# A change to a kernel

A Trainium2 kernel in raw Bass. Each change is traced through the code before it is run; then its result is given, and at the end why.

## The inputs

From the reference program:

~~~python
D_MODEL = 1024
BATCH = 1
SEQ = 2048
DEPTH = 1
DEC_BATCH = 8
DEC_SEQ = 8
PAST_LEN = 8192
PAGE_SIZE = 128
N_HEADS = 8
N_KV_HEADS = 2
HEAD_DIM = 64
GQA_GROUP = N_HEADS // N_KV_HEADS
N_IDX_HEADS = 8
D_IDX = 64
TOPK_MAX = 256
HGRN_HEADS = 4
HGRN_DK = 128
HGRN_DV = 128
HGRN_CHUNK = 64
NUM_BUCKETS = 32
MAX_EXACT = 16
MAX_DISTANCE = 128
ATTN_WIDTH = N_HEADS * HEAD_DIM
HGRN_WIDTH = HGRN_HEADS * HGRN_DV
MIX_WIDTH = ATTN_WIDTH + HGRN_WIDTH
D_FF = 4 * D_MODEL
QUERY_BLOCK = 128
EPS = 1e-6
kernel_name = "hymba_dsa_hgrn2_sandwich_step"
_drawn_inputs = setup_inputs
def setup_inputs(seed: int = 0) -> dict:
    key = jax.random.key(seed)
    ks = jax.random.split(key, 24)
    n_pages = PAST_LEN // PAGE_SIZE
    used = DEC_BATCH * n_pages
    n_phys = used + max(1, used // 4)
    proj = sum(_split_sizes())
    def nrm(k, shape, scale=1.0):
        return jax.random.normal(k, shape, dtype=jnp.float32) * scale
    def gain(k, shape):
        return 1.0 + nrm(k, shape, 0.02)
    page_table = jax.random.permutation(ks[0], n_phys)[:used].reshape(DEC_BATCH, n_pages).astype(jnp.int32)
    return {
        "x_prompt": nrm(ks[1], (BATCH, SEQ, D_MODEL)),
        "x_sample": nrm(ks[2], (DEC_BATCH, DEC_SEQ, D_MODEL)),
        "cache_k": nrm(ks[3], (DEPTH, n_phys, PAGE_SIZE, N_KV_HEADS, HEAD_DIM)),
        "cache_v": nrm(ks[4], (DEPTH, n_phys, PAGE_SIZE, N_KV_HEADS, HEAD_DIM)),
        "cache_idx_k": nrm(ks[5], (DEPTH, n_phys, PAGE_SIZE, D_IDX)),
        "state_hgrn": nrm(ks[6], (DEPTH, DEC_BATCH, HGRN_HEADS, HGRN_DK, HGRN_DV), 0.5),
        "page_table": page_table,
        "rel_bias": nrm(ks[7], (NUM_BUCKETS, N_HEADS), 0.5),
        "hgrn_lb_logits": nrm(ks[8], (DEPTH + 1, HGRN_HEADS * HGRN_DK)),
        "norm_pre_mix": gain(ks[9], (DEPTH, D_MODEL)),
        "norm_post_mix": gain(ks[10], (DEPTH, D_MODEL)),
        "norm_pre_mlp": gain(ks[11], (DEPTH, D_MODEL)),
        "norm_post_mlp": gain(ks[12], (DEPTH, D_MODEL)),
        "w_in": nrm(ks[13], (DEPTH, D_MODEL, proj), D_MODEL ** -0.5),
        "w_out": nrm(ks[14], (DEPTH, MIX_WIDTH, D_MODEL), MIX_WIDTH ** -0.5),
        "hgrn_out_norm": gain(ks[15], (DEPTH, HGRN_WIDTH)),
        "w_up": nrm(ks[16], (DEPTH, D_MODEL, D_FF), D_MODEL ** -0.5),
        "w_down": nrm(ks[17], (DEPTH, D_FF, D_MODEL), D_FF ** -0.5),
    }
def setup_inputs(seed=0):
    import zlib
    import numpy as np
    out = dict(_drawn_inputs(seed))
    spreads = {}
    factors = {'norm_post_mix': 10.737,
     'norm_pre_mlp': 37.81,
     'norm_post_mlp': 61.421,
     'hgrn_out_norm': 10.901,
     'rel_bias': 3.639,
     'cache_k': 3.232}
    for name, (base, spread) in spreads.items():
        noise = np.random.default_rng([zlib.crc32(name.encode()), seed]).standard_normal(out[name].shape)
        drawn = base * np.exp(spread * noise) if base else spread * noise
        out[name] = __import__('jax').numpy.asarray(drawn.astype(out[name].dtype))
    for name, factor in factors.items():
        out[name] = (out[name] * factor).astype(out[name].dtype)
    return out
~~~

## The kernel

This version passes the check below. Parts that the changes do not touch are left out, as marked.

~~~python
import math
from contextlib import ExitStack
import numpy as np
import concourse.bass as bass
from concourse import mybir
F32 = mybir.dt.float32
F32R = mybir.dt.float32r
BF16 = mybir.dt.bfloat16
I32 = mybir.dt.int32
ALU = mybir.AluOpType
ACT = mybir.ActivationFunctionType
AX = mybir.AxisListType
D = 1024
T = 2048
NS, TS = 8, 8
TA = T + NS * TS
P = 128
KD = D // P
HEADS, KVH, DH = 8, 2, 64
GROUP = HEADS // KVH
IH, DI = 8, 64
# ... lines 22 to 28 left out
C_Q, C_K, C_V, C_QI, C_KI, C_WI, C_RQ, C_RF, C_RI, C_RG, PROJ = np.cumsum(
# ... lines 30 to 34 left out
LEVELS = 7
LEAST_K = 1e-37
ST = 512
NST = T // ST
class Chain:
    def __init__(self, eng, sem, base=0):
        self.eng, self.sem, self.base, self.n = eng, sem, base, 0
# ... lines 42 to 45 left out
def memory(nc, ctx):
    def sb(name, shape, dt=F32):
        return ctx.enter_context(nc.sbuf_tensor(name, shape, dt))
    def ps(name, shape, dt=F32):
        return ctx.enter_context(nc.psum_tensor(name, shape, dt))
    def sem(name):
        return nc.alloc_semaphore(name)
    return sb, ps, sem
def own_semaphores(nc, stage, *args):
    with nc.cleanup_on_exit():
        stage(nc, *args)
def projections(nc, io, sc):
    RAW = 3
    CW = 2 * ST
    KV = 328
# ... lines 61 to 67 left out
    with ExitStack() as ctx:
        sb, ps, sem = memory(nc, ctx)
# ... lines 70 to 73 left out
        ident = sb("identA", [P, P])
# ... lines 75 to 103 left out
        kv_rdy, g_mul, exf_done, q_rdy, rq_rdy, qi_rdy, v_rdy = (sem(f"a_{n}") for n in ("kv", "gmul", "exf", "q", "rq", "qi", "v"))
# ... lines 105 to 135 left out
        with nc.Block() as block:
            @block.sync
            def _(sp):
                cols = io["w_in"][0].rearrange("(k p) c -> p k c", p=P)
                def load(g):
                    b, kind, kk = g % RAW, KINDS[g % PER // 4], g % 4
                    own = slice(2 * kk, 2 * kk + 2)
                    if kind == "kv":
                        dst = raw[:, b, 0:2 * KV].rearrange("p (k c) -> p k c", k=2)
                        sp.dma_start(dst[:, :, 0:256], cols[:, own, C_K:C_K + 256]).then_inc(w_in[b], 16)
                        sp.dma_start(dst[:, :, 256:KV], cols[:, own, C_KI:C_KI + 72]).then_inc(w_in[b], 16)
                    elif kind == "q":
                        dst = raw[:, b, :].rearrange("p (k c n d) -> p k n c d", k=2, c=GROUP, n=KVH)
# ... lines 149 to 152 left out
                    else:
                        c0 = {"rq": C_RQ, "rf": C_RF, "qi": C_QI, "ri": C_RI, "rg": C_RG}[kind]
# ... lines 155 to 162 left out
                def store(i, p):
                    tok = slice(i * ST, (i + 1) * ST)
                    def rows(t):
# ... lines 166 to 221 left out
                sp.dma_start(gain[:, :], io["norm_pre_mix"].rearrange("o (k p) -> p (o k)", p=P),
                             allow_slow_non_contiguous=True).then_inc(gain_in, 16)
                for g in range(1, RAW):
                    load(g)
                sp.dma_start(lbl[:, :, :], io["hgrn_lb_logits"].rearrange("n (h p) -> p n h", p=P),
                             allow_slow_non_contiguous=True).then_inc(const_rdy, 16)
# ... lines 228 to 258 left out
            def _(act):
# ... lines 260 to 305 left out
                def sample(p):
                    def rows(kind, b, n):
# ... lines 308 to 387 left out
            def _(dve):
# ... lines 389 to 403 left out
                def rows(i):
# ... lines 405 to 555 left out
            def _(pe):
# ... lines 557 to 590 left out
                for i in range(NST):
                    h = aT[:, i % 2, :, :, :]
                    for p in range(PER):
# ... lines 594 to 598 left out
                        for n in range(4):
# ... lines 600 to 604 left out
                            for k2 in range(2):
                                k = 2 * kk + k2
                                first, last = k == 0, k == KD - 1
# ... lines 608 to 621 left out
                        if p in (5, 6):
                            c0 = 0 if p == 5 else 256
# ... lines 624 to 636 left out
                        if i == END - 1 and p == 18:
                            pe.wait_ge(hs_rdy, 1)
                            for k in range(KD):
                                pe.transpose(acc[:, 7, k * SR:(k + 1) * SR], xs[:, k * P:(k + 1) * P], ident[0:SR, 0:SR]).then_inc(turned_s, 1)
# ... lines 641 to 650 left out
                        if i == END and p in (13, 17, 21, 25):
                            n = (p - 13) // 4
                            b = (0, 1, 0, 1)[n]
                            pe.wait_ge(zrow_rdy, n + 1)
                            for c in range(RH):
# ... lines 656 to 662 stand in the diff
    SUBS = 2 * (LEVELS - 1)
    with ExitStack() as ctx:
        sb, ps, sem = memory(nc, ctx)
        qt, kt, bt = (sb(n, [P, 2, RH, P]) for n in ("r_q", "r_k", "r_b"))
        vt, gt = sb("r_v", [P, 2, RH, P]), sb("r_g", [P, 2, RH, P])
        ident = sb("identR", [P, P])
        lmask = sb("level_masks", [P, SLOTS, P], I32)
# ... lines 670 to 679 left out
        S = sb("state", [P, RH, P])
# ... lines 681 to 691 left out
        x_rdy, lv_done, cp_done = sem("r_x"), sem("r_lv"), sem("r_cp")
        qe_rdy, kd_rdy, kdT_done, kdn_rdy = sem("r_qe"), sem("r_kd"), sem("r_kdT"), sem("r_kdn")
# ... lines 694 to 701 stand in the diff
                body(par, 0, par)
            with eng.Fori(1, NCH // 2 - 1) as j:
# ... lines 704 to 717 left out
        with nc.Block() as block:
            @block.sync
            def _(sp):
                sp.dma_start(ident[:, :], io["ident"]).then_inc(const_rdy, 16)
                sp.dma_start(lmask[:, :, :], io["levels_joined"]).then_inc(const_rdy, 16)
                def load(g, par):
                    for dst, src in ((bt, "rbT"), (qt, "rqT"), (kt, "rkT")):
                        sp.dma_start(dst[:, par, :, :],
                                     sc[src][:, :, bass.ds(g * P, P)].rearrange("h p t -> p h t")).then_inc(in_rdy[par], 16)
                    sp.dma_start(vt[:, par, :, :].rearrange("p h v -> p (h v)"),
                                 sc["ri"][bass.ds(g * P, P), :]).then_inc(in_rdy[par], 16)
                def load_gate(g, par):
                    sp.dma_start(gt[:, par, :, :].rearrange("p h v -> p (h v)"),
                                 sc["rg"][bass.ds(g * P, P), :]).then_inc(gate_rdy[par], 16)
                def store(g, par):
                    sp.wait_ge(done, g + 1)
                    sp.sem_inc(spare, 1)
                    sp.dma_start(sc["mix"][bass.ds(g * P, P), 512:1024],
                                 mx[:, par, :, :].rearrange("p h v -> p (h v)")).then_inc(mix_out[par], 16)
# ... lines 737 to 755 stand in the diff
                        sp.sem_inc(spare, 1)
                        load(2 * j + par + 2, par)
# ... lines 758 to 763 left out
                sp.wait_ge(s_rdy, NCH)
                sp.dma_start(io["state_prompt"].rearrange("o b h d v -> d (o b h) v"), S[:, :, :]).then_inc(st_out, 16)
# ... lines 766 to 777 stand in the diff
                    pool.sem_inc(spare, 1)
                    for n in range(1, LEVELS):
# ... lines 780 to 784 left out
                        _, bs, ref = halves(flat(bt[:, par, :, :]), l)
                        ref = ref.to_broadcast([P, RH * P // (2 * m), m])
# ... lines 787 to 798 stand in the diff
                        act.activation(junk[:, :], pO[:, par, h * P:(h + 1) * P], ACT.Square,
                                       accum_out=st[:, 0, h:h + 1]).then_inc(sq_done, 1)
# ... lines 801 to 810 left out
                def body(g, j, par):
                    first = isinstance(g, int) and g == 0
# ... lines 813 to 837 left out
                    if not first:
# ... lines 839 to 841 left out
                    act.activation(kdn[:, :, :].rearrange("p h t -> p (h t)"), pT[:, :], ACT.Copy).then_inc(kdn_rdy, 1)
# ... lines 843 to 846 left out
            @block.vector
            def _(dve):
# ... lines 849 to 864 stand in the diff
                    dve.wait_ge(o_done, g + 1)
                    dve.wait_ge(s_done, g + 1)
# ... lines 867 to 898 left out
                def body(g, j, par):
                    first = isinstance(g, int) and g == 0
# ... lines 901 to 912 left out
                    for n in range(LEVELS):
                        dve.wait_ge(exp_done, LEVELS * g + n + 1)
                        _, x, _ = halves(X[:, ORDER[n], :], ORDER[n])
                        _, qs, _ = halves(flat(q), ORDER[n])
                        dve.tensor_tensor(x, x, qs, ALU.mult).then_inc(x_rdy, 1)
# ... lines 918 to 986 left out
NT = T // P
FIRST = TOPK // P
SEARCHED = list(range(FIRST, NT))
NSRCH = len(SEARCHED)
WIDTH = [(i + 1) * P for i in range(NT)]
OFF = np.cumsum([0] + WIDTH).tolist()
SOFF = [o - OFF[FIRST] for o in OFF]
def split_search():
    cost, mine = {"dve": 4400.0, "act": 5500.0}, {"dve": [], "act": []}
    for i in sorted(SEARCHED, key=lambda i: -WIDTH[i]):
# ... lines 997 to 1001 left out
def search_columns(dt, at):
    nd0 = (len(dt) - 1) // 2
    return nd0, dt[:nd0] + at + dt[nd0:]
def attention(nc, io, sc):
    with ExitStack() as ctx:
        sb, _, _ = memory(nc, ctx)
        bad_s = sb("badS", [P, NEWC], BF16)
# ... lines 1009 to 1022 stand in the diff
                sb = memory(nc, sctx)[0]
                score_s = sb("scoreS", [P, NEWC])
                first = {n: sb(n, shape, dt) for n, shape, dt in (
# ... lines 1026 to 1032 stand in the diff
            own_semaphores(nc, mark_prompt_and_recur_sample, io, sc, score, keep)
        own_semaphores(nc, attend_prompt, io, sc)
def load_index_queries(eng, sc, qr, n, done):
    i, b = SEARCHED[n], n % 2
    for half in range(2):
        src = sc["qiT"][:, 64 * half:64 * half + 64, i * P:(i + 1) * P].rearrange("b p t -> p b t")
        for r in range(0, P, 64):
            eng.dma_start(qr[r:r + 64, b, half:IH:2, :], src).then_inc(done, 16)
def score_prompt_and_search_sample(nc, io, sc, score, score_s, keep, first):
    UNITS = [(i, c, w, h) for i in SEARCHED for c, w in ([(0, WIDTH[i])] if WIDTH[i] <= 2 * ST else [(0, 2 * ST), (2 * ST, WIDTH[i] - 2 * ST)])
             for h in range(IH)]
    tile_end = [n + 1 for n, (i, c, w, h) in enumerate(UNITS) if (h, c + w) == (IH - 1, WIDTH[i])]
    with ExitStack() as ctx:
        sb, ps, sem = memory(nc, ctx)
        kiT, kh, qr, qs, wi = (first[n] for n in ("kiT", "ki_high", "qi_rows", "qi_parts", "wi"))
        RB, DB = 3, 3
        R = sb("relu", [P, RB, 2 * ST])
        sent = sb("sentinel", [P, P])
# ... lines 1051 to 1054 left out
        q_rdy = [sem(f"i_q{b}") for b in range(2)]
        dots_done, relu_done, acc_done = sem("i_dots"), sem("i_relu"), sem("i_acc")
        q_hi, q_lo = sem("i_q_hi"), sem("i_q_lo")
# ... lines 1058 to 1079 left out
        with nc.Block() as block:
            @block.sync
            def _(sp):
# ... lines 1083 to 1085 left out
                for n in range(2, NSRCH):
                    if n >= 4:
                        sp.wait_ge(q_lo, n - 3)
                    load_index_queries(sp, sc, qr, n, q_rdy[n % 2])
                sp.wait_ge(bt_rdy, HEADS)
                sp.dma_start(sc["skew"].rearrange("h p w -> p h w"), skew[:, :, :]).then_inc(sk_out, 16)
                sp.wait_ge(sk_out, 16)
            @block.gpsimd
# ... lines 1094 to 1099 stand in the diff
                pool.wait_ge(q_lo, NSRCH - 2)
            @block.tensor
            def _(pe):
# ... lines 1103 to 1107 left out
                for u, (i, c0, wide, h) in enumerate(UNITS):
                    b = SEARCHED.index(i) % 2
                    if h == 0 and c0 == 0 and SEARCHED.index(i) >= 2:
                        pe.wait_ge(q_lo, SEARCHED.index(i) - 1)
# ... lines 1112 to 1115 left out
                    for c in range(0, wide, ST):
                        w = min(ST, wide - c)
                        k = slice(c0 + c, c0 + c + w)
                        pe.matmul(dots[:, u % DB, c:c + w], qs[:, b, h, :], kh[:, k], start=True, stop=False)
                        mm = pe.matmul(dots[:, u % DB, c:c + w], qs[:, b, h, :], kiT[:, k].bitcast(F32R), start=False, stop=True)
                    mm.then_inc(dots_done, 1)
# ... lines 1122 to 1124 left out
                        pe.matmul(bt, rbw[:, head_at[u], :], boh[:, :], start=True, stop=True).then_inc(bt_ps, 1)
                for r in LATE_FOLD:
# ... lines 1127 to 1144 stand in the diff
                    act.activation(R[:, u % RB, 0:wide], dots[:, u % DB, 0:wide], ACT.Relu).then_inc(relu_done, 1)
                    if u in round_of:
                        count(round_of[u])
            @block.vector
            def _(dve):
                link = Chain(dve, chain_s)
                def count(r):
                    dve.wait_ge(ds_cnt, r)
                    dve.tensor_scalar(jd_s[:, :], score_s[:, 0:ND_S], cf_s[:, 0:1], None, ALU.is_ge, ALU.add,
# ... lines 1154 to 1169 left out
                dve.memset(sent[:, :], SENT).then_inc(z_rdy, 1)
                dve.wait_ge(z_rdy, 1)
                for u, (i, c0, wide, h) in enumerate(UNITS):
# ... lines 1173 to 1182 left out
                    if h == 0:
                        dve.tensor_scalar(s, r, wi[:, i, h:h + 1], None, ALU.mult).then_inc(acc_done, 1)
                    else:
                        dve.wait_ge(acc_done, u)
                        dve.scalar_tensor_tensor(s, r, wi[:, i, h:h + 1], s, ALU.mult, ALU.add).then_inc(acc_done, 1)
                    if (h, c0 + wide) == (IH - 1, WIDTH[i]):
                        dve.wait_ge(acc_done, u + 1)
                        dve.copy_predicated(score[:, SOFF[i + 1] - P:SOFF[i + 1]], later[:, :], sent[:, :]).then_inc(z_rdy, 1)
# ... lines 1191 to 1197 left out
                dve.wait_ge(z_rdy, 1 + NSRCH)
def mark_prompt_and_recur_sample(nc, io, sc, score, keep):
# ... lines 1200 to 1204 left out
    with ExitStack() as ctx:
        sb, ps, sem = memory(nc, ctx)
# ... lines 1207 to 1223 left out
        ident, lmask, ind = sb("identS", [P, P]), sb("level_masksS", [P, LEVELS + 1, P], I32), sb("seq_of", [NQ, NS])
# ... lines 1225 to 1231 left out
        ld, a_st, d_st, p_st, sample_out = sem("s_ld"), sem("s_act"), sem("s_dve"), sem("s_pe"), sem("s_out")
        pick, ns_mm, ns_add = sem("s_pick"), sem("s_nsmm"), sem("s_nsadd")
        with nc.Block() as block:
            @block.sync
            def _(sp):
                sp.dma_start(later[:, :], io["later"]).then_inc(const_rdy, 16)
                for dst, n in ((q, "rqT"), (k, "rkT"), (bq, "rbT")):
                    sp.dma_start(dst[:, :, :], sc[n][:, :, T:TA].rearrange("h p t -> p h t")).then_inc(ld, 16)
                sp.dma_start(v[:, :], sc["ri"][T:TA, :]).then_inc(ld, 16)
# ... lines 1241 to 1440 left out
def attend_prompt(nc, io, sc):
    PAIRS = [(i, n) for i in range(NT) for n in range(KVH)]
    UNITS = [(i, GROUP * n + g) for i, n in PAIRS for g in range(GROUP)]
    with ExitStack() as ctx:
        sb, ps, sem = memory(nc, ctx)
        kT, kh = sb("kT", [P, KVH, T]), sb("k_high", [P, KVH, T], F32R)
        VS = sb("v_parts", [P, NT, KVH, 2, DH], F32R)
        qr, qs = sb("q_rows", [P, 2, HEADS, P]), sb("q_parts", [P, 2, HEADS, P], F32R)
# ... lines 1449 to 1451 left out
        E = sb("probs", [P, 2, GROUP, T])
        V = E[:, 1, 0, :].rearrange("p (i n d) -> p i n d", i=NT, n=KVH)
        near = E[:, 1, 1, :].rearrange("p (h w) -> p h w", h=HEADS)
        ident = E[:, 1, 3, ST:ST + P]
# ... lines 1456 to 1467 left out
        q_rdy = [sem(f"p_q{b}") for b in range(2)]
# ... lines 1469 to 1471 left out
        t_done, th_rdy, tl_rdy, pv_done = sem("p_t"), sem("p_th"), sem("p_tl"), sem("p_pv")
        ot_rdy, r_done, rec_rdy, o_rdy = sem("p_ot"), sem("p_r"), sem("p_rec"), sem("p_o")
        k_hi, k_lo, q_hi, q_lo, v_hi, v_lo = (sem("p_" + n) for n in ("k_hi", "k_lo", "q_hi", "q_lo", "v_hi", "v_lo"))
# ... lines 1475 to 1499 left out
        with nc.Block() as block:
# ... lines 1501 to 1619 left out
            def _(act):
                def q_high(i):
                    act.wait_ge(q_rdy[i % 2], 64 * (i // 2 + 1))
                    if i >= 2:
                        act.wait_ge(lg_done, unit_end[HEADS * (i - 1) - 1])
                    act.activation(qs[:, i % 2, :, :], qr[:, i % 2, :, :], ACT.Copy).then_inc(q_hi, 1)
# ... lines 1626 to 1658 left out
                act.activation(bias[:, 0, :, :], near, ACT.Copy).then_inc(b_hi, 1)
                act.wait_ge(v_rdy, 16)
                act.activation(VS[:, :, :, 0, :], V[:, :, :, :], ACT.Copy).then_inc(v_hi, 1)
# ... lines 1662 to 1679 left out
            def _(dve):
# ... lines 1681 to 1689 left out
                def masked(n):
# ... lines 1691 to 1697 left out
                    if c == 0 and p >= 2:
                        dve.wait_ge(t_done, first_step[p - 1])
# ... lines 1700 to 1748 left out
NQ = NS * TS
NR = PAST // P
NCOL = NR // 2 * P
NA_S = 3200
NEWC = NCOL + TS
# ... lines 1754 to 1771 stand in the diff
        nd, nr_, na_ = sem("x_nd"), sem("x_nr"), sem("x_na")
        kiT, kh, qr, qs = (first[n] for n in ("kiT", "ki_high", "qi_rows", "qi_parts"))
        ki_in, q_in, const_in = sem("x_ki_in"), [sem(f"x_q_in{b}") for b in range(2)], sem("x_const_in")
        keys_hi, keys_lo, prompt_q_hi, prompt_q_lo = (sem("x_p_" + n) for n in ("k_hi", "k_lo", "q_hi", "q_lo"))
        HT = T // 2
        SPLIT_K, SPLIT_Q = (24, 28), (36, 40)
# ... lines 1778 to 1783 stand in the diff
                for n in ("bits", "bits_negated", "fold", "fold_twice", "later"):
                    sp.dma_start(first[n][:, :], io[n]).then_inc(const_in, 16)
                sp.dma_start(first["wi"][:, :, :], sc["wi"][0:T, :].rearrange("(i p) h -> p i h", p=P)).then_inc(const_in, 16)
                sp.wait_ge(const_in, 96)
# ... lines 1788 to 1805 stand in the diff
                        mm = pe.transpose(tp[:, n % NB, x * P:(x + 1) * P], G[:, n % 4, x * P:(x + 1) * P], ident[:, :])
                    mm.then_inc(t_done, 1)
                def dots(n):
                    if n == 0:
                        pe.wait_ge(q_lo, 1)
# ... lines 1811 to 1814 left out
                    pe.matmul(o, q2[:, 0, j, :], KT[:, n % NB, 0, :], start=True, stop=False)
                    pe.matmul(o, q2[:, 0, j, :], KT[:, n % NB, 1, :], start=False, stop=False)
                    pe.matmul(o, q2[:, 1, j, :], KT[:, n % NB, 0, :], start=False, stop=True).then_inc(d_done, 1)
                def weigh(n):
# ... lines 1819 to 1823 left out
                        pe.wait_ge(sc_rdy, c - 1)
                    o = ap[:, c % 2, :]
# ... lines 1826 to 1831 stand in the diff
                    if 2 <= n < NG + 2:
                        dots(n - 2)
                    if n >= 4:
# ... lines 1835 to 1840 stand in the diff
                pe.wait_ge(nr_, 1)
                for j in range(NS):
                    mm = pe.matmul(tp[:, 1, 0:TS], W[:, j, :], RN[:, TS * j:TS * (j + 1)], start=(j == 0), stop=(j == NS - 1))
# ... lines 1844 to 1851 stand in the diff
                    if n < NG:
                        act.wait_ge(t_done, n + 1)
                        if n >= NB:
                            act.wait_ge(d_done, n - NB + 1)
                        act.activation(KT[:, n % NB, 0, :], tp[:, n % NB, :], ACT.Copy).then_inc(k_hi, 1)
# ... lines 1857 to 1862 left out
                    if n in SPLIT_K:
                        g = SPLIT_K.index(n)
                        if g == 0:
                            act.wait_ge(ki_in, 16)
                        act.activation(kh[:, g * HT:(g + 1) * HT], kiT[:, g * HT:(g + 1) * HT], ACT.Copy).then_inc(keys_hi, 1)
                    if n in SPLIT_Q:
                        b = SPLIT_Q.index(n)
                        act.wait_ge(q_in[b], 64)
                        act.activation(qs[:, b, :, :], qr[:, b, :, :], ACT.Copy).then_inc(prompt_q_hi, 1)
                act.wait_ge(r_hi, NG)
                act.wait_ge(keys_hi, 2)
# ... lines 1874 to 1882 stand in the diff
                sv = score[:, 0:NCOL].rearrange("a (x p) -> a x p", x=NR // 2)
                for n in range(NG + 5):
                    if n == 2:
                        dve.wait_ge(q_hi, 1)
                        dve.tensor_tensor(q2[:, 1, :, :], qb[:, :, :], q2[:, 0, :, :].bitcast(F32), ALU.subtract).then_inc(q_lo, 1)
                        dve.wait_ge(w_hi, 1)
                        dve.tensor_tensor(W2[:, 1, :, :], W[:, :, :], W2[:, 0, :, :].bitcast(F32), ALU.subtract).then_inc(w_lo, 1)
                    if n < NG:
# ... lines 1891 to 1894 left out
                    if 0 <= m < NG:
# ... lines 1896 to 1898 left out
                    if n - 2 in SPLIT_K:
                        g = SPLIT_K.index(n - 2)
                        c = slice(g * HT, (g + 1) * HT)
                        dve.wait_ge(keys_hi, g + 1)
                        dve.tensor_tensor(kiT[:, c].bitcast(F32R), kiT[:, c], kh[:, c].bitcast(F32), ALU.subtract).then_inc(keys_lo, 1)
                    if n - 2 in SPLIT_Q:
                        b = SPLIT_Q.index(n - 2)
                        dve.wait_ge(prompt_q_hi, b + 1)
                        dve.tensor_tensor(qs[64:P, b, :, :], qr[64:P, b, :, :], qs[64:P, b, :, :].bitcast(F32),
# ... lines 1908 to 1912 left out
                    if n == NG + 2:
                        dve.wait_ge(nd, 1)
                        dve.tensor_scalar(RN[:, :], tp[:, 0, 0:NS * TS], 0.0, None, ALU.max).then_inc(nr_, 1)
                dve.wait_ge(na_, 1)
                dve.tensor_copy(score[:, NCOL:NEWC], tp[:, 1, 0:TS]).then_inc(sc_rdy, 1)
                dve.wait_ge(sc_rdy, 9)
                dve.copy_predicated(score[:, NCOL:NEWC], unseen[:, :], sent[:, :]).then_inc(sc_rdy, 1)
# ... lines 1920 to 1926 stand in the diff
    with ExitStack() as ctx:
        sb, ps, sem = memory(nc, ctx)
        F, flip = keep["F_s"], keep["flip_s"]
        jd = sb("y_jd", [P, NEWC], BF16)
        eq, W = sb("y_eq", [P, NEWC], BF16), sb("y_within", [P, NG, Y, P], BF16)
        before, own = sb("y_before", [P, NG, P]), sb("y_own", [P, 2, Y * P])
        total, upto, base, zero = (sb(n, [P, P]) for n in ("y_total", "y_upto", "y_base", "y_zero"))
        own_new = sb("y_own_new", [P, TS])
        side, t = sb("y_side", [P, NEWC], BF16), sb("y_t", [P, 2, Y * P], BF16)
        fold, back, backb = sb("y_fold", [P, P]), sb("y_back", [P, P]), sb("y_back_bf", [P, P], BF16)
        cd, need = (sb(n, [P, 1]) for n in ("y_cd", "y_need"))
        cand, D = (sb(n, [P, 1], I32) for n in ("y_cand", "y_D"))
        Ff, cf = (a[:, :].bitcast(F32) for a in (F, cand))
        pc, pp = ps("y_pc", [P, ST]), ps("y_pp", [P, 4, ST])
        ld, d_cnt, folded, chain, F_rdy, side_rdy = (sem("y_" + n) for n in ("ld", "dc", "fo", "ch", "F", "side"))
        own_rdy, rank_mm, t_rdy, bad_rdy = (sem("y_" + n) for n in ("own", "rank", "t", "bad"))
        def columns(g):
            return slice(g * Y * P, (g + 1) * Y * P) if g < NG else slice(NCOL, NEWC)
        def width(g):
            return Y * P if g < NG else TS
        with nc.Block() as block:
            @block.sync
            def _(sp):
                for dst, n in ((fold, "fold"), (back, "minus_other_half")):
                    sp.dma_start(dst[:, :], io[n]).then_inc(ld, 16)
            @block.tensor
            def _(pe):
                pe.wait_ge(ld, 32)
# ... lines 1955 to 1957 left out
                for g in range(NG + 1):
                    pe.wait_ge(own_rdy, min(g + 1, NG))
# ... lines 1960 to 1965 left out
            def _(act):
                act.wait_ge(F_rdy, 1)
                act.activation(side[:, :], score[:, :], ACT.Sign, bias=Ff[:, 0:1], scale=-1.0).then_inc(side_rdy, 1)
# ... lines 1969 to 1972 left out
            def _(dve):
# ... lines 1974 to 1976 left out
                dve.tensor_scalar(jd[:, :], score[:, :], cf[:, 0:1], None, ALU.is_ge, ALU.add, accum_out=cd[:, 0:1]).then_inc(d_cnt, 1)
                dve.wait_ge(ld, 32)
# ... lines 1979 to 1984 left out
                dve.tensor_scalar(jd[:, :], score[:, :], Ff[:, 0:1], None, ALU.is_gt, ALU.add, accum_out=cd[:, 0:1]).then_inc(d_cnt, 1)
# ... lines 1986 to 2003 left out
                def own_ranks(g):
# ... lines 2005 to 2007 left out
                    dve.tensor_tensor(o, W[:, g, :, :], before[:, g:g + 1, :].to_broadcast([P, Y, P]), ALU.add).then_inc(own_rdy, 1)
# ... lines 2009 to 2019 left out
                dve.wait_ge(bad_rdy, NG + 1)
def attend_sample_and_search_prompt(nc, io, sc, bad, gkv, score, keep):
# ... lines 2022 to 2026 left out
    with ExitStack() as ctx:
        sb, ps, sem = memory(nc, ctx)
        ident = sb("identZ", [P, P])
        qb = sb("q_blocks", [P, NS, HQ])
# ... lines 2031 to 2042 left out
        id_rdy, push_in, q_rdy, new_rdy, z = (sem("z_" + n) for n in ("id", "push", "q", "new", "z"))
        k_in, v_in = [sem(f"z_k{b}") for b in range(KB)], [sem(f"z_v{b}") for b in range(VB)]
        t_done, t_rdy, t_used = sem("z_turned"), sem("z_copied"), sem("z_used")
# ... lines 2046 to 2069 left out
        def first(phase):
# ... lines 2071 to 2079 left out
        with nc.Block() as block:
# ... lines 2081 to 2105 left out
            def _(pool):
                ksrc = io["cache_k"][0].rearrange("a (c r) n d -> (a c) (r n d)", c=8)
                vsrc = io["cache_v"][0].rearrange("a (c r) n d -> (a c) (r n d)", c=8)
                def place(g):
# ... lines 2110 to 2365 left out
def output_and_mlp(nc, io, sc):
# ... lines 2367 to 2373 left out
    with ExitStack() as ctx:
        sb, ps, sem = memory(nc, ctx)
        def shared(name, shape, skip):
            with ExitStack() as place:
                at, _, _ = memory(nc, place)
# ... lines 2379 to 2395 left out
        gain, ident = sb("gain_pre_mlp", [P, KD]), sb("identM", [P, P])
# ... lines 2397 to 2454 left out
        with nc.Block() as block:
            @block.sync
            def _(sp):
# ... lines 2458 to 2480 left out
                sp.dma_start(gain[:, :], io["norm_pre_mlp"].rearrange("o (k p) -> p (o k)", p=P),
                             allow_slow_non_contiguous=True).then_inc(gain_in, 16)
# ... lines 2483 to 2499 left out
            def _(pool):
                flat = lambda a: a.rearrange("b s d -> (b s) d")
                def rows(a, j):
# ... lines 2503 to 2533 left out
            def _(act):
# ... lines 2535 to 2539 left out
                def place(i, p):
# ... lines 2541 to 2719 left out
            def _(dve):
# ... lines 2721 to 2758 left out
                def rows(j, t):
# ... lines 2760 to 2978 left out
            def _(pe):
# ... lines 2980 to 3019 left out
                def body(i, nxt, prev):
# ... lines 3021 to 3101 left out
                    def column(q, j, t):
# ... lines 3103 to 3117 left out
                        first, last = dd == 0 and j == 0, dd == NF // 2 - 1 and j == 1
# ... lines 3119 to 3154 left out
def constants():
# ... lines 3156 to 3173 left out
    r2, hq, q = row // 64, row % 64, row % TS
# ... lines 3175 to 3180 left out
    sample = {
        "seq_of": (np.arange(NQ)[:, None] // TS == np.arange(NS)[None, :]).astype(np.float32),
        "odd_half": np.stack([(row % 2) * 8, (row % 2) * 4], 1).astype(np.float32),
        "same_query": ((r2[:, None, None] == np.arange(2)[None, :, None])
                       & (q[:, None, None] == new[None, None, :])).astype(np.float32),
        "unseen_new": ((r2[:, None] == 0) | (new[None, :] > q[:, None])).astype(np.int32),
# ... lines 3187 to 3189 left out
    return {**sample, "ident": np.eye(P, dtype=np.float32), "least_count": wide(np.array(least, np.float32)),
# ... lines 3191 to 3194 left out
def views(io):
    io = dict(io)
    for g in ("prompt", "sample"):
        for n in ("k", "v"):
            io[f"{n}_{g}"] = io[f"{n}_{g}"].rearrange("o b t n d -> (o b t) (n d)")
        io[f"idx_k_{g}"] = io[f"idx_k_{g}"].rearrange("o b t d -> (o b t) d")
# ... lines 3201 to 3207 stand in the diff
    import concourse.bacc as bacc
    from concourse.bass_utils import run_bass_kernel_spmd
    arrays = {n: np.ascontiguousarray(a) for n, a in inputs.items()}
    arrays["pages_by_half"] = np.ascontiguousarray(np.repeat(arrays.pop("page_table"), 2, axis=1).T)
    arrays.update({n: np.ascontiguousarray(a) for n, a in constants().items()})
    nc = bacc.Bacc("TRN2", target_bir_lowering=False, num_devices=1)
    io = {n: nc.dram_tensor("in_" + n, a.shape, mybir.dt.from_np(a.dtype), kind="ExternalInput").ap() for n, a in arrays.items()}
    for n, shape in _OUTS:
        io[n] = nc.dram_tensor("out_" + n, shape, F32, kind="ExternalOutput").ap()
    sc = {n: nc.dram_tensor("scratch_" + n, shape, F32).ap() for n, shape in _SCRATCH.items()}
    sc["bad"] = nc.dram_tensor("scratch_bad", (P, OFF[NT]), BF16).ap()
# ... lines 3219 to 3221 left out
~~~

## The check

Each version is built for the chip and then run in the instruction-level simulator with its race detector on. The run must end, and the outputs must be finite and agree with the reference within bounds. A version can fail by a data race, a semaphore race, a deadlock, NaN or inf, wrong values, a read of memory that it has not written, or a refusal by the build. The simulator fills memory that was never written with NaN and refuses most reads of bytes that still belong to an earlier tile.

## Change 1, to the kernel above

~~~diff
--- before.py
+++ after.py
@@ -656,7 +656,7 @@
                                 mm = pe.transpose(acc[:, bank_s(KINDS[p // 4 - 1]), c * SR:(c + 1) * SR], zrow[:, b, c * P:(c + 1) * P],
                                                   ident[0:SR, 0:SR])
                             mm.then_inc(sT_ps, 1)
-def recurrence_prompt(nc, io, sc, gidx, gkv, ahead):
+def recurrence_prompt(nc, io, sc):
     NCH = T // P
     ORDER = [6, 5, 0, 1, 2, 3, 4]
     SLOTS = LEVELS - 1
@@ -694,8 +694,6 @@
         o_done, s_done, s_rdy, sq_done = sem("r_o"), sem("r_s"), sem("r_srdy"), sem("r_sq")
         ms_rdy, rs_done, mix_rdy, done = sem("r_ms"), sem("r_rs"), sem("r_mixr"), sem("r_done")
         chain, spare, st_out = sem("r_chain"), sem("r_spare"), sem("r_stout")
-        x_zero, x_pages, x_base, x_idx, x_ld, x_rows = (sem("r_x_" + n) for n in ("zero", "pages", "base", "idx", "ld", "rows"))
-        qb, wd, kn = (ahead[n] for n in ("qi_blocks", "wi_rows", "ki_new"))
         CHAIN = 4
         def chunks(eng, body):
             for par in range(2):
@@ -737,19 +735,6 @@
                 for par in range(2):
                     load(par, par)
                     load_gate(par, par)
-                for dst, n in (("identX", "ident"), ("same_query", "same_query"), ("unseen", "unseen_new")):
-                    sp.dma_start(ahead[dst].ap(), io[n]).then_inc(x_ld, 16)
-                sp.wait_ge(x_zero, 2)
-                sp.dma_start(kn[64:128, :, :], sc["kiT"][64:128, T:TA].rearrange("p (j t) -> p j t", j=NS)).then_inc(x_ld, 16)
-                wsrc = sc["wi"][T:TA, :].rearrange("(j q) h -> h q j", q=TS)
-                for r2 in range(2):
-                    for h in range(IH):
-                        r = 64 * r2 + TS * h
-                        sp.dma_start(qb[64 * r2:64 * r2 + 64, :, r:r + TS],
-                                     sc["qiT"][h // 2, 64 * (h % 2):64 * (h % 2) + 64, T:TA].rearrange("p (j t) -> p j t", j=NS))\
-                            .then_inc(x_ld, 16)
-                        sp.dma_start(wd[r:r + TS, :], wsrc[h], allow_slow_non_contiguous=True).then_inc(x_ld, 16)
-                sp.wait_ge(x_ld, 16 * LOADS)
                 with sp.Fori(0, NCH // 2 - 1) as j:
                     for par in range(2):
                         sp.wait_ge(s_done, 2 * j + par + 1)
@@ -766,12 +751,6 @@
                 sp.wait_ge(st_out, 16)
             @block.gpsimd
             def _(pool):
-                pool.memset(qb[:, :, :], 0.0).then_inc(x_zero, 1)
-                pool.memset(kn[:, :, :], 0.0).then_inc(x_zero, 1)
-                pool.wait_ge(x_idx, 12)
-                for n in range(4):
-                    pool.indirect_dma_start(ahead["ki_rows"][:, n, :], None, io["cache_idx_k"][0].rearrange("a (c r) d -> (a c) (r d)", c=16),
-                                            bass.IndirectOffsetOnAxis(ap=gidx[:, n, 0:1], axis=0)).then_inc(x_rows, 16)
                 def body(g, j, par):
                     pool.wait_ge(in_rdy[par], 64 * j + 64)
                     pool.wait_ge(bk_rdy, g + 1)
@@ -787,12 +766,9 @@
                         pool.tensor_tensor(of, ref, kf, ALU.subtract).then_inc(sub_done, 1)
                         pool.tensor_tensor(os, bs, ref, ALU.subtract).then_inc(sub_done, 1)
                 chunks(pool, body)
-                pool.wait_ge(x_rows, 64)
             @block.scalar
             def _(act):
                 act.preload_act_table_set("natural_log_exp_and_others")
-                act.dma_start(ahead["pages"][:, :], io["pages_by_half"]).then_inc(x_pages, 16)
-                act.dma_start(ahead["odd_half"][:, :], io["odd_half"]).then_inc(x_pages, 16)
                 def squares(g, par):
                     act.wait_ge(o_done, g + 1)
                     for h in range(RH):
@@ -849,16 +825,6 @@
                 dve.memset(AT[:, :, :, :], 0.0).then_inc(spare, 1)
                 dve.memset(S[:, :, :], 0.0).then_inc(spare, 1)
                 dve.wait_ge(spare, 2)
-                pages, odd, base = (ahead[n] for n in ("pages", "odd_half", "base"))
-                dve.wait_ge(x_pages, 32)
-                dve.tensor_scalar(base[:, 0, :], pages[:, :], 16.0, odd[:, 0:1], ALU.mult, ALU.add).then_inc(x_base, 1)
-                dve.tensor_scalar(base[:, 1, :], pages[:, :], 8.0, odd[:, 1:2], ALU.mult, ALU.add).then_inc(x_base, 1)
-                dve.wait_ge(x_base, 2)
-                for c in range(8):
-                    dve.tensor_scalar(gidx[:, :, c], base[:, 0, :], float(c), None, ALU.add).then_inc(x_idx, 1)
-                for c in range(4):
-                    dve.tensor_scalar(gkv[:, :, c], base[:, 1, :], float(c), None, ALU.add).then_inc(x_idx, 1)
-                dve.wait_ge(x_idx, 12)
                 dve.wait_ge(const_rdy, 32)
                 dve.sem_inc(mix_out[1], 16)
                 def add_state(g, par):
@@ -1009,14 +975,6 @@
         gidx = sb("gather_idx", [P, NS, 8], I32)
         gkv = sb("gather_kv", [P, NS, 4], I32)
         keep = {n: sb(n, [P, w], I32) for n, w in (("F", NSRCH), ("flip", NSRCH), ("F_s", 1), ("flip_s", 1))}
-        with ExitStack() as place:
-            at = memory(nc, place)[0]
-            at("ahead_skip", [P, SOFF[NT] + NEWC + 2 * T + 4 * IH * P + NT * IH + 3 * P + 64])
-            ahead = {n: at(n, shape, dt) for n, shape, dt in (
-                ("identX", [P, P], F32), ("pages", [P, NS], I32), ("odd_half", [P, 2], F32), ("base", [P, 2, NS], I32),
-                ("qi_blocks", [P, NS, P], F32), ("wi_rows", [P, NS], F32), ("same_query", [P, 2, TS], F32),
-                ("wi_blocks", [P, NS, P], F32), ("ki_new", [P, NS, TS], F32), ("unseen", [P, TS], I32), ("ki_rows", [P, 4, ST], F32))}
-        own_semaphores(nc, recurrence_prompt, io, sc, gidx, gkv, ahead)
         with ExitStack() as pctx:
             score = memory(nc, pctx)[0]("score", [P, SOFF[NT]])
             with ExitStack() as sctx:
@@ -1026,7 +984,7 @@
                     ("kiT", [P, T], F32), ("ki_high", [P, T], F32R), ("qi_rows", [P, 2, IH, P], F32), ("qi_parts", [P, 2, IH, P], F32R),
                     ("wi", [P, NT, IH], F32), ("later", [P, P], I32), ("bits", [P, 32], I32), ("bits_negated", [P, 32], I32),
                     ("fold", [P, P], F32), ("fold_twice", [P, P], F32))}
-                own_semaphores(nc, index_sample, io, sc, score_s, gidx, first, ahead)
+                own_semaphores(nc, index_sample, io, sc, score_s, gidx, gkv, first)
                 own_semaphores(nc, score_prompt_and_search_sample, io, sc, score, score_s, keep, first)
                 own_semaphores(nc, mark_sample, io, score_s, bad_s, keep)
             own_semaphores(nc, attend_sample_and_search_prompt, io, sc, bad_s, gkv, score, keep)
@@ -1094,6 +1052,9 @@
             def _(pool):
                 for n in range(2, NSRCH):
                     b = n % 2
+                    pool.wait_ge(q_rdy[b], 64 * (n // 2))
+                    pool.wait_ge(dots_done, tile_end[n - 2])
+                    pool.tensor_copy(qs[:, b, :, :], qr[:, b, :, :]).then_inc(q_hi, 1)
                     pool.wait_ge(q_hi, n - 1)
                     pool.tensor_tensor(qs[64:P, b, :, :], qr[64:P, b, :, :], qs[64:P, b, :, :].bitcast(F32),
                                        ALU.subtract).then_inc(q_lo, 1)
@@ -1127,18 +1088,12 @@
                     fold_counts(r)
             @block.scalar
             def _(act):
-                def q_high(n):
-                    act.wait_ge(q_rdy[n % 2], 64 * (n // 2))
-                    act.wait_ge(dots_done, tile_end[n - 2])
-                    act.activation(qs[:, n % 2, :, :], qr[:, n % 2, :, :], ACT.Copy).then_inc(q_hi, 1)
                 def count(r):
                     act.wait_ge(cand_rdy, r + 1)
                     act.wait_ge(as_cnt, r)
                     act.activation(ja_s[:, :], score_s[:, ND_S:NEWC], ACT.Sign, bias=ncf_s[:, 0:1], accum_out=ca[:, 0:1])\
                         .then_inc(as_cnt, 1)
                 for u, (i, c0, wide, h) in enumerate(UNITS):
-                    if h == 2 and c0 == 0 and 1 <= SEARCHED.index(i) < NSRCH - 1:
-                        q_high(SEARCHED.index(i) + 1)
                     act.wait_ge(dots_done, u + 1)
                     if u >= RB:
                         act.wait_ge(acc_done, u - RB + 1)
@@ -1754,18 +1709,21 @@
 ND_S = NEWC - NA_S
 LEAST_S = float(2 * TOPK - 1 - 2 * NA_S)
 HQ = HEADS * TS
-def index_sample(nc, io, sc, score, gidx, first, ahead):
+def index_sample(nc, io, sc, score, gidx, gkv, first):
     NG, NB = 64, 3
     with ExitStack() as ctx:
         sb, ps, sem = memory(nc, ctx)
-        ident, qb, wd, e2, W, kn, unseen, G = (ahead[n] for n in (
-            "identX", "qi_blocks", "wi_rows", "same_query", "wi_blocks", "ki_new", "unseen", "ki_rows"))
-        sb("ahead_place", [P, P + 2 * NS * P + 4 * NS + 2 + 2 * TS + NS * TS + TS + 4 * ST + 64])
-        q2, W2 = sb("qi_block_parts", [P, 2, NS, P], F32R), sb("wi_block_parts", [P, 2, NS, P], F32R)
+        ident, pages, odd = sb("identX", [P, P]), sb("pages", [P, NS], I32), sb("odd_half", [P, 2])
+        base = sb("base", [P, 2, NS], I32)
+        qb, q2 = sb("qi_blocks", [P, NS, P]), sb("qi_block_parts", [P, 2, NS, P], F32R)
+        wd, e2 = sb("wi_rows", [P, NS]), sb("same_query", [P, 2, TS])
+        W, W2 = sb("wi_blocks", [P, NS, P]), sb("wi_block_parts", [P, 2, NS, P], F32R)
+        kn = sb("ki_new", [P, NS, TS])
+        G = sb("ki_rows", [P, 4, ST])
         KT, RL = sb("ki_turned", [P, NB, 2, ST], F32R), sb("reluS", [P, NB, 2, ST], F32R)
-        RN, sent = sb("relu_new", [P, NS * TS]), sb("sentS", [P, TS])
+        RN, sent, unseen = sb("relu_new", [P, NS * TS]), sb("sentS", [P, TS]), sb("unseen", [P, TS], I32)
         tp, dp, ap = ps("xT", [P, NB, ST]), ps("xD", [P, NB, ST]), ps("xA", [P, 2, ST])
-        z = sem("x_z")
+        ld, ldw, id_rdy, z, gi = sem("x_ld"), sem("x_ldw"), sem("x_id"), sem("x_z"), sem("x_gi")
         g_in = [sem(f"x_g{b}") for b in range(4)]
         t_done, k_hi, k_lo, d_done, r_hi, r_lo, a_done, sc_rdy = (sem("x_" + n) for n in ("t", "kh", "kl", "d", "rh", "rl", "a", "s"))
         q_hi, q_lo, w_rdy, w_hi, w_lo = (sem("x_" + n) for n in ("qh", "ql", "w", "wh", "wl"))
@@ -1778,6 +1736,18 @@
         with nc.Block() as block:
             @block.sync
             def _(sp):
+                sp.dma_start(pages[:, :], io["pages_by_half"]).then_inc(gi, 16)
+                sp.dma_start(odd[:, :], io["odd_half"]).then_inc(gi, 16)
+                sp.dma_start(ident[:, :], io["ident"]).then_inc(id_rdy, 16)
+                sp.dma_start(e2[:, :, :], io["same_query"]).then_inc(ldw, 16)
+                sp.dma_start(unseen[:, :], io["unseen_new"]).then_inc(ld, 16)
+                sp.wait_ge(z, 2)
+                for r2 in range(2):
+                    for h in range(IH):
+                        sp.dma_start(qb[64 * r2:64 * r2 + 64, :, 64 * r2 + TS * h:64 * r2 + TS * (h + 1)],
+                                     sc["qiT"][h // 2, 64 * (h % 2):64 * (h % 2) + 64, T:TA].rearrange("p (j t) -> p j t", j=NS))\
+                            .then_inc(ld, 16)
+                sp.dma_start(kn[64:128, :, :], sc["kiT"][64:128, T:TA].rearrange("p (j t) -> p j t", j=NS)).then_inc(ld, 16)
                 sp.dma_start(kiT[:, :], sc["kiT"][:, 0:T]).then_inc(ki_in, 16)
                 for n in range(2):
                     load_index_queries(sp, sc, qr, n, q_in[n])
@@ -1788,18 +1758,19 @@
             @block.gpsimd
             def _(pool):
                 src = io["cache_idx_k"][0].rearrange("a (c r) d -> (a c) (r d)", c=16)
-                for n in range(4, NG):
+                pool.wait_ge(gi, 32 + 12)
+                for n in range(NG):
                     c, j = n // NS, n % NS
-                    pool.wait_ge(t_done, n - 3)
+                    if n >= 4:
+                        pool.wait_ge(t_done, n - 3)
                     pool.indirect_dma_start(G[:, n % 4, :], None, src,
                                             bass.IndirectOffsetOnAxis(ap=gidx[:, j, c:c + 1], axis=0)).then_inc(g_in[n % 4], 16)
                 for b in range(4):
-                    pool.wait_ge(g_in[b], 16 * (NG // 4 - 1))
+                    pool.wait_ge(g_in[b], 16 * (NG // 4))
             @block.tensor
             def _(pe):
                 def turn(n):
-                    if n >= 4:
-                        pe.wait_ge(g_in[n % 4], 16 * (n // 4))
+                    pe.wait_ge(g_in[n % 4], 16 * (n // 4 + 1))
                     if n >= NB:
                         pe.wait_ge(k_lo, n - NB + 1)
                     for x in range(4):
@@ -1826,6 +1797,7 @@
                     pe.matmul(o, W2[:, 0, j, :], RL[:, n % NB, 0, :], start=(j == 0), stop=False)
                     pe.matmul(o, W2[:, 0, j, :], RL[:, n % NB, 1, :], start=False, stop=False)
                     pe.matmul(o, W2[:, 1, j, :], RL[:, n % NB, 0, :], start=False, stop=(j == NS - 1)).then_inc(a_done, 1)
+                pe.wait_ge(id_rdy, 16)
                 for n in range(NG + 4):
                     if n < NG:
                         turn(n)
@@ -1835,6 +1807,7 @@
                         weigh(n - 4)
                     if n == NG + 1:
                         pe.wait_ge(k_lo, NG)
+                        pe.wait_ge(ld, 16 * LOADS)
                         for j in range(NS):
                             mm = pe.matmul(tp[:, 0, TS * j:TS * (j + 1)], qb[:, j, :], kn[:, j, :], start=True, stop=True)
                         mm.then_inc(nd, 1)
@@ -1844,8 +1817,14 @@
                 mm.then_inc(na_, 1)
             @block.scalar
             def _(act):
+                wsrc = sc["wi"][T:TA, :].rearrange("(j q) h -> h q j", q=TS)
+                for r2 in range(2):
+                    for h in range(IH):
+                        r = 64 * r2 + TS * h
+                        act.dma_start(wd[r:r + TS, :], wsrc[h], allow_slow_non_contiguous=True).then_inc(ldw, 16)
                 for n in range(NG + 2):
                     if n == 2:
+                        act.wait_ge(ld, 16 * LOADS)
                         act.activation(q2[:, 0, :, :], qb[:, :, :], ACT.Copy).then_inc(q_hi, 1)
                         act.wait_ge(w_rdy, NS)
                         act.activation(W2[:, 0, :, :], W[:, :, :], ACT.Copy).then_inc(w_hi, 1)
@@ -1874,9 +1853,19 @@
                 act.wait_ge(prompt_q_hi, 2)
             @block.vector
             def _(dve):
+                dve.memset(qb[:, :, :], 0.0).then_inc(z, 1)
+                dve.memset(kn[:, :, :], 0.0).then_inc(z, 1)
                 dve.memset(W[:, :, :], 0.0).then_inc(z, 1)
                 dve.memset(sent[:, :], SENT).then_inc(z, 1)
-                dve.wait_ge(z, 2)
+                dve.wait_ge(gi, 32)
+                dve.tensor_scalar(base[:, 0, :], pages[:, :], 16.0, odd[:, 0:1], ALU.mult, ALU.add).then_inc(z, 1)
+                dve.tensor_scalar(base[:, 1, :], pages[:, :], 8.0, odd[:, 1:2], ALU.mult, ALU.add).then_inc(z, 1)
+                dve.wait_ge(z, 6)
+                for c in range(8):
+                    dve.tensor_scalar(gidx[:, :, c], base[:, 0, :], float(c), None, ALU.add).then_inc(gi, 1)
+                for c in range(4):
+                    dve.tensor_scalar(gkv[:, :, c], base[:, 1, :], float(c), None, ALU.add).then_inc(gi, 1)
+                dve.wait_ge(ldw, 16 * 17)
                 for j in range(NS):
                     dve.tensor_scalar(W[:, j, :].rearrange("p (r j q) -> p r j q", r=2, j=NS)[:, :, j, :], e2[:, :, :],
                                       wd[:, j:j + 1], None, ALU.mult).then_inc(w_rdy, 1)
@@ -1920,7 +1909,7 @@
                 dve.wait_ge(sc_rdy, 10)
                 dve.wait_ge(keys_lo, 2)
                 dve.wait_ge(prompt_q_lo, 2)
-LOADS = 3 + 1 + 32
+LOADS = 1 + 16 + 1
 def mark_sample(nc, io, score, bad, keep):
     NX, Y = NR // 2, 4
     NG = NX // Y
@@ -3201,7 +3190,8 @@
     return io
 def trunk(nc, io, sc):
     io = views(io)
-    own_semaphores(nc, projections, io, sc)
+    for stage in (projections, recurrence_prompt):
+        own_semaphores(nc, stage, io, sc)
     attention(nc, io, sc)
     own_semaphores(nc, output_and_mlp, io, sc)
 def kernel(**inputs):
~~~

### Trace

1. Hunks in order.
- `recurrence_prompt` loses `gidx, gkv, ahead` and the semaphores `x_zero` to `x_rows`.
- Its sync, gpsimd, scalar and vector blocks lose the ahead loads, the `qb`/`kn` memsets, four gathers, and the `base`/`gidx`/`gkv` arithmetic.
- `attention` loses the `ahead` placement and the recurrence call; `index_sample` now takes `gkv`.
- `score_prompt_and_search_sample`: the `q_high` copy `qr` to `qs` (F32R) moves from ACT to `pool.tensor_copy`, with `q_rdy`, `dots_done`, `q_hi`.
- `index_sample` allocates the former `ahead` tensors itself; new semaphores `ld, ldw, id_rdy, gi`.
- SP loads `pages, odd, ident, e2, unseen, qb, kn`; it waits `z >= 2`.
- Pool gathers all 64 groups into `G`; PE waits on `g_in`, `id_rdy` and `ld`.
- ACT loads `wd`; DVE takes over the memsets and index arithmetic on `z` and `gi`.
- `LOADS` goes from 36 to 18; `trunk` runs the recurrence before `attention`.

2. Removed blocks in `recurrence_prompt`. The waits on `x_zero`, `x_ld`, `x_idx`, `x_rows`, `x_pages` and `x_base` leave together with their increments. `dve.wait_ge(spare, 2)` and `dve.wait_ge(const_rdy, 32)` stay. No printed line names `LOADS` or `ahead` there any more.

3. `ld` count. `unseen` gives 1 DMA, the `qb` loop 2 × 8 = 16, and `kn` 1. That is 18 DMAs, 288 = `16 * LOADS`. ACT before reading `qb` and PE before the `qb`/`kn` matmul both wait for the full count. DVE reads `qb` after `q_hi >= 1`, which follows ACT's wait. DVE reads `unseen` after `na_`, which follows PE's wait on `ld`.

4. `ldw` count. `e2` gives 1 DMA and ACT gives 16, so 17. `dve.wait_ge(ldw, 16 * 17)` precedes the read of `e2` and `wd`. Rows r = 0, 8, ..., 120 of 8 rows each cover all 128 partitions of `wd`.

5. `gi`. The `pages` and `odd` DMAs give 32; DVE's 12 increments come only after its own `dve.wait_ge(gi, 32)`, so only the DMAs can meet that wait. The pool waits 44, the total. Both waits have a single way of being met, and `gidx` is complete before the first gather.

6. `z`. DVE increments it six times: the memsets of `qb`, `kn`, `W`, `sent`, then two `base` writes. `dve.wait_ge(z, 6)` covers all of them before `base` is read and before `W` is partly overwritten. Can `sp.wait_ge(z, 2)` be met by other increments than the `qb` and `kn` memsets? All increments come from one engine and are attached to its instructions. The Trainium skill, page "PSUM — Partial Sum Buffer", states that the VectorE queue is strict FIFO and that engine-attached updates fire on completion. It does not state completion order for VectorE outright. The four memsets write disjoint tensors, and no other engine adds to `z`, so the counts 1 and 2 belong to the first two instructions in the queue. Residual risk is small.

7. Gathers into `G`. Slot n % 4. For n = 0 to 3 no `t_done` wait is needed; PE `turn(0)` waits `g_in[0] >= 16`. At n = 4 the pool waits `t_done >= 1`, meaning `turn(0)` has finished reading slot 0, and `turn(4)` waits `g_in[0] >= 32`. At n = 33 the pool waits `t_done >= 30` (turn 29, slot 1), and PE waits `g_in[1] >= 144`, the ninth gather. At n = 63 PE waits `g_in[3] >= 256`, equal to the final `16 * (NG // 4)`. One DMA per slot is in flight at a time. For n below 4, c = 0 and j = n, matching the old `gidx[:, n, 0:1]`. `ident` is covered by `pe.wait_ge(id_rdy, 16)`.

8. Deadlock in `index_sample`? ACT at n = 2 waits on `ld` (SP, needing only `z >= 2`) and `w_rdy` (DVE, needing `gi` and `ldw`, both from DMAs issued without waits). DVE reaches its loop after those. The chain has no cycle.

9. Space. The former `ahead` tensors were overlaid through `ahead_place` with the same column sum plus 64, so the stage's total does not grow.

10. Pool copy, synchronisation. With TOPK 256, FIRST = 2 and NSRCH = 14. At n = 2, b = 0: waits `q_rdy[0] >= 64` and `dots_done >= tile_end[0]`, the copy makes `q_hi` 1, and `wait_ge(q_hi, 1)` orders the subtract. At n = 13: `q_rdy[1] >= 384` (sixth load of slot 1), `tile_end[11]`, `q_hi >= 12`. SP's load for n = 4 waits `q_lo >= 1`, the subtract of n = 2, which follows the copy. PE waits `q_lo >= n - 1` for tile n; tile n − 2 needs only `q_lo >= n - 3`, so no cycle forms. The `q_hi` wait also separates the two Pool instructions, which the Trainium skill, page "GPSIMD Engine Reference", requires between cores.

11. Pool copy, legality. Both operands are SBUF, so the PSUM ban on GpSimd does not apply. The output `qs` is float32r from an fp32 source. The Trainium skill does not say whether a GpSimd copy may write float32r. What the code gives is the printed `pool.tensor_tensor(qs[64:P, b, :, :], ...)` after it, which writes the same float32r tensor on the same engine, so the dtype is accepted there as an output. The copy opcode itself remains an open, modest risk.

12. Pool copy, values. Could a different rounding break the high/low split? `qr` holds the same data in rows 0–63 and 64–127. The upper rows of `qs` become `qr - qs` computed from what the copy actually stored. High plus low therefore equals `qr` up to the rounding of the low part, whichever way the copy rounds. Without rounding the low part is zero and the high part is whole. If the copy rounds, the dot products keep their precision whichever way it rounds.

13. ACT after the removal. `q_high` took only the `q_rdy` and `dots_done` waits guarding its own copy. The Relu keeps `act.wait_ge(dots_done, u + 1)`. `gkv` is now written in `index_sample`, three stages before `attend_sample_and_search_prompt` reads it; its reader lines are left out.

14. Weighing. Every new semaphore count matches its increments, every moved tensor has a writer and a full-count wait before its first read, and no cycle was found. The riskiest new access is SP's load into `qb` and `kn` over the memsets, closed by `sp.wait_ge(z, 2)`. Next is the float32r copy on GpSimd, closed for ordering by `pool.wait_ge(dots_done, tile_end[n - 2])` and open only to a build refusal. The forecast is that the version passes.

Verdict before the run: it passes the check (chance of passing: 80 in 100).

### Result

The version failed with a data race.

~~~text
RaceCondition: Serialization hazard (Pool instruction with Q7 core 0 reading SBUF partitions 64-79 then Pool instruction with Q7 core 4 reading SBUF partitions 64-79): the earlier instruction is Pool instruction #267 and engine Pool is only synchronized with Pool instructions through #266 when the current instruction issues; two Q7 cores both reading, or both writing, the same 16 SBUF partitions at the same time can corrupt data and hang the Pool engine (seen on trn2 hardware). Make the Pool engine wait for the earlier instruction's completion before it issues the current one.
Earlier instruction:
I-10071 :  PL TensorTensor wait:S[i_q_hi]>=1 out=[dt.float32r@qi_parts_set+131072:[[2048, 64], [1, 1024]]] in=[dt.float32@qi_rows_set+131072:[[2048, 64], [1, 1024]], dt.float32@qi_parts_set+131072:[[2048, 64], [1, 1024]]] op=AluOpType.subtract  update:S[i_q_lo]++1
Current instruction:
I-10074 :  PL TensorCopy wait:S[i_dots]>=16 out=[dt.float32r@qi_parts_set+1024:[[2048, 128], [1, 1024]]] in=[dt.float32@qi_rows_set+1024:[[2048, 128], [1, 1024]]]  update:S[i_q_hi]++1
~~~

## Trying a fix

The earlier instruction is the Pool subtract of n = 2: it waits for `q_hi` 1 and covers `64:P`. Cores are counted from an operand's start partition, so its core 0 reads partitions 64-79. The current instruction is the full copy of n = 3: `i_dots` >= 16 is `tile_end[1]`, two tiles of eight units. There core 4 reads 64-79. `pool.wait_ge(q_hi, n - 1)` orders copy before subtract inside one turn, which is all that step 10 checked. Nothing orders a subtract before the next turn's copy; the added `pool.tensor_copy` set this off. A repair must make copy n wait for subtract n - 1, whose count on `q_lo` is n - 2. Placed before the copy, one wait serves every turn; the last subtract already has `pool.wait_ge(q_lo, NSRCH - 2)`. No other printed Pool lines show the slip.

~~~diff
--- before.py
+++ after.py
@@ -1055,4 +1055,6 @@
                     pool.wait_ge(q_rdy[b], 64 * (n // 2))
                     pool.wait_ge(dots_done, tile_end[n - 2])
+                    if n > 2:
+                        pool.wait_ge(q_lo, n - 2)
                     pool.tensor_copy(qs[:, b, :, :], qr[:, b, :, :]).then_inc(q_hi, 1)
                     pool.wait_ge(q_hi, n - 1)
~~~

Every copy from n = 3 to 13 now starts after the previous subtract has completed, and the old `q_hi` wait orders the other half of each turn. The new wait needs only an earlier Pool instruction, so it adds no cycle, and it changes no count and no space. What remains is a fault hidden behind the first: the float32r copy's values, or a later stage not yet reached. Both seem unlikely. Chance of passing: 88 in 100.

The patched version passed the check.

The pass bears out the missing order between trips; the patched version was not run on a chip. The patch cures the fault: each later copy waits for the previous subtract to complete, giving up only their possible overlap on Pool. `pool.wait_ge(q_lo, n - 1)` after the subtract would also serve. "which is all that step 10 checked" is too narrow: that step also recounted the `q_rdy`, `dots_done` and `q_lo` waits. "A repair must make copy n wait for subtract n - 1" is too strict: returning the copy to ACT, where it ran before the change, would also take this pair off Pool.

## Why change 1 failed

By the message, two Q7 cores must not both read, or both write, the same 16 partitions at once; the two reads of `qr` that it names touch disjoint bytes. Before the change the copy ran on ACT and this Pool loop held only subtracts with one start partition, so each core kept its partitions. On trn2 such meetings have been seen to corrupt data and hang the engine, as the message says; whether these two meet depends on timing.

The trace in hindsight. Step 10 stopped short: "The `q_hi` wait also separates the two Pool instructions" is true, but only of copy then subtract within one trip. The other adjacency, subtract of trip n then copy of trip n + 1, was never visited.

The printed loop shows the gap. `dots_done >= tile_end[n - 1]` before the copy of trip n + 1 implies only `q_lo >= n - 2`, while the subtract of trip n makes `q_lo` n − 1. The page cited in that step warns that consecutive Pool instructions are no barrier between cores.

Step 14's "closed for ordering by `pool.wait_ge(dots_done, tile_end[n - 2])`" holds against PE, but its "open only to a build refusal" was false: the copy was open to a race with the previous trip's subtract. The counts in steps 3 to 5 and 7 recount correctly. The code behind the risks named in steps 6 and 11 is unchanged in the patched version, which built and passed in the simulator, so neither risk came true there.

To carry over. When a compute instruction is added to a GpSimd loop, check it against every Pool compute instruction that no wait separates from it, including those across the loop's trip boundary. If both read, or both write, some of the same partitions through operands that start at different partitions, look for a wait on the earlier one's completion, even where the bytes are disjoint.
